# A change to a kernel

A Trainium2 kernel in raw Bass. Each change is traced through the code before it is run; then its result is given, and at the end why.

## The inputs

From the reference program:

~~~python
D_MODEL = 1024
BATCH = 1
SEQ = 256
DEPTH = 1
DEC_BATCH = 8
DEC_SEQ = 16
PAST_LEN = 128
CHUNK = 64
HEAD_DIM = 64
H_A = 8
H_B = 8
D_A = H_A * 2 * HEAD_DIM
D_B = H_B * HEAD_DIM
BAND_CHUNKS = 8
REL_CLIP = 128
Q_BLOCK = 128
SPLITS = [D_A, 2 * D_A, 3 * D_A, 3 * D_A + D_B, 3 * D_A + 2 * D_B, 3 * D_A + 3 * D_B,
          3 * D_A + 3 * D_B + D_MODEL]
N_IN = 3 * D_A + 3 * D_B + 2 * D_MODEL
N_EXPERTS = 64
TOP_K = 8
N_GROUP = 8
TOPK_GROUP = 4
D_EXPERT = 256
ROUTED_SCALE = 2.5
EXPERT_BLOCK = 256
ALPHA = (2 * DEPTH) ** 0.25
BETA = (8 * DEPTH) ** -0.25
LN_EPS = 1e-5
NEG = -1e30
kernel_name = "streaming_diffattn_chunkband_moe_step"
~~~

The reference program's inputs, by name, type and shape:

~~~text
x_prompt: float32 [1, 256, 1024]
x_sample: float32 [8, 16, 1024]
cache_k_diff: float32 [1, 8, 128, 8, 2, 64]
cache_v_diff: float32 [1, 8, 128, 8, 128]
cache_k_band: float32 [1, 8, 128, 8, 64]
cache_v_band: float32 [1, 8, 128, 8, 64]
c_prompt: float32 [1, 1024]
c_sample: float32 [8, 1024]
w_ada: float32 [1, 1024, 6144]
b_ada: float32 [1, 6144]
w_in: float32 [1, 1024, 6656]
b_in: float32 [1, 6656]
lambda_q1: float32 [1, 64]
lambda_k1: float32 [1, 64]
lambda_q2: float32 [1, 64]
lambda_k2: float32 [1, 64]
subln_g: float32 [1, 128]
rel_bias: float32 [1, 8, 257]
p_a: float32 [1, 1024, 1024]
p_b: float32 [1, 512, 1024]
w_out: float32 [1, 1024, 1024]
ln1_g: float32 [1, 1024]
ln1_b: float32 [1, 1024]
w_router: float32 [1, 1024, 64]
e_bias: float32 [1, 64]
w1: float32 [1, 64, 1024, 256]
w3: float32 [1, 64, 1024, 256]
w2: float32 [1, 64, 256, 1024]
ws1: float32 [1, 1024, 256]
ws3: float32 [1, 1024, 256]
ws2: float32 [1, 256, 1024]
ln2_g: float32 [1, 1024]
ln2_b: float32 [1, 1024]
~~~

## The kernel

This version passes the check below. Parts that the changes do not touch are left out, as marked.

~~~python
from contextlib import ExitStack
import concourse.bass as bass
import concourse.mybir as mybir
import numpy as np
ALU = mybir.AluOpType
ACT = mybir.ActivationFunctionType
AX = mybir.AxisListType
F32 = mybir.dt.float32
F16 = mybir.dt.float16
I32 = mybir.dt.int32
U32 = mybir.dt.uint32
F32R = mybir.dt.float32r
P = 128
D = 1024
KD = D // P
SEQ, NSEQ, NF, PAST = 256, 8, 16, 128
NC = 1 + NSEQ
# ... lines 18 to 25 left out
N_IN = 3 * DA + 3 * DB + 2 * D
CW = 512
E, TOPK, NG, TOPG, F = 64, 8, 8, 4, 256
SLOTS = 64
BASE = 32
PAIRS = E // 2
XB = E + (TOK * TOPK - E * (BASE + 1)) // SLOTS
NBLK = PAIRS + XB
ROUTED_SCALE = 2.5
ALPHA = 2.0 ** 0.25
LAM_INIT = 0.2
EPS = 1e-5
SM = HD ** -0.5
PW = 2
WB = 2 * PW
QC = {0: 0, 1: 4, 6: 8}
# ... lines 42 to 47 stand in the diff
        link(dve.bn_stats(stats[:, 6 * i:6 * i + 6], x[:, CW * i:CW * i + CW]))
    link(dve.bn_aggr(mv[:, :], stats[:, :]))
    dve.tensor_scalar(mv[:, 1:2], mv[:, 1:2], EPS, None, ALU.add).then_inc(ln.var_done, 1)
    ln.count += 1
    dve.wait_ge(ln.rstd_done, ln.count)
    link(dve.tensor_scalar(out, x, mv[:, 0:1], rstd[:, 0:1], ALU.subtract, ALU.mult))
def layer_norm_state(t, sb, sem, tag):
    ln = Shared()
    ln.stats, ln.mv, ln.rstd = sb("stats" + tag, [P, 12]), sb("mv" + tag, [P, 2]), sb("rstd" + tag, [P, 1])
    ln.power, ln.count = t.power, 0
    ln.var_done, ln.rstd_done = sem("var_done" + tag), sem("rstd_done" + tag)
    return ln
def rsqrts(pool, ln, *norms):
    for n in norms:
        pool.wait_ge(ln.var_done, n + 1)
# ... lines 63 to 73 left out
def condition_and_project(nc, t, constants):
    PS = t.PS
    with ExitStack() as ctx:
        sb = lambda n, s, d=F32: ctx.enter_context(nc.sbuf_tensor(n, s, d))
        sem = t.phase_semaphore
        NM = 2 * D // CW
# ... lines 80 to 83 left out
        c_rows = spare[0:NC, 2 * NM * P:2 * NM * P + D]
        bias_c = t.obT[:, :, :].rearrange("p k q -> p (k q)")[:, 0:NM * P].rearrange("p (c n) -> p c n", c=NM)
        nT, cT, u_hi, u_lo, w_hi, w_lo = t.hT, t.cT, t.u_hi, t.u_lo, t.w_hi, t.w_lo
# ... lines 87 to 91 left out
        ada += [x[:, :, :].rearrange("p a b -> p (a b)")[:, 0:4 * CW] for x in (t.oaT, t.band_p)]
        ada = [x.rearrange("p (k n) -> p k n", k=4) for x in ada]
        silu_done, ct_mm, ct_zero, ct_done = sem("silu_done"), sem("ct_mm"), sem("ct_zero"), sem("ct_done")
        n_done, nt_mm, nt_ev = sem("n_done"), sem("nt_mm"), sem("nt_ev")
        ada_mm, ada_ev, modt_mm, modt_ev = sem("ada_mm"), sem("ada_ev"), sem("modt_mm"), sem("modt_ev")
        u_done, ut_hi, ut_lo = sem("u_done"), sem("ut_hi"), sem("ut_lo")
        cond_step = sem("cond_dve")
        keys = t.X[:, :, :].rearrange("p n d -> p (n d)").rearrange("p (a n d) -> p a n d", a=2, n=NT)
        b_col = sb("b_col", [P, NU])
        lent = t.hT[:, :, :].rearrange("p k q -> p (k q)")
        b_row = lent[:, 0:2 * CW].rearrange("p (i n) -> p i n", i=2)
        gate = lent[:, 2 * CW:4 * CW].rearrange("p (i n) -> p i n", i=2)
        b_q = lent[:, 4 * CW:4 * CW + 2 * P].rearrange("p (i n) -> p i n", i=2)
        mod_q = lent[:, 5 * CW:5 * CW + 2 * P].rearrange("p (i n) -> p i n", i=2)
# ... lines 106 to 112 stand in the diff
        bin_in = sem("bin_in")
        g_add, g_sig = sem("g_add"), sem("g_sig")
        g_out = [sem(f"g_out{i}") for i in range(2)]
        hi_done, lo_done, half0_mm = sem("hi_done"), sem("lo_done"), sem("half0_mm")
        z_mm, z_ev_act, z_ev_dve = sem("z_mm"), sem("z_ev_act"), sem("z_ev_dve")
        kt_mm, kt_ev, v_out = sem("kt_mm"), sem("kt_ev"), sem("v_out")
        k_out = [sem(f"k_out{i}") for i in range(2)]
        NCH = N_IN // CW
        RC = [c for c in range(NCH) if c not in QC]
        KEYS = list(KC)
        FLIPS = 6
        jobs = [(c, i) for c in range(NCH) for i in range(4 if c in QC else NT)]
        of_chunk = [[n for n, j in enumerate(jobs) if j[0] == c] for c in range(NCH)]
        act_jobs = [n for n, (c, _) in enumerate(jobs) if c in QC]
# ... lines 127 to 134 left out
        def _(sp):
# ... lines 136 to 140 left out
            def load_ada(idx):
                for h in range(2):
                    sp.dma_start(ada[2 * idx + h], half_of(t.w_ada, 2 * ORDER[idx] + h)).then_inc(ada_in[2 * idx + h], 16)
            def load_late_ada(c):
# ... lines 145 to 148 left out
                src = t.w_ada[0].rearrange("(k p) n -> p k n", p=P)[:, :, CW * (A0 + c):CW * (A0 + c) + CW]
                sp.dma_start(wada[0], src[:, 0:6]).then_inc(ada2_in, 16)
                sp.dma_start(wada[1], src[:, 6:8]).then_inc(ada2_in, 16)
                if c == 0:
                    sp.wait_ge(ut_lo, 4)
                for j in range(4):
                    n0 = CW * (A0 + c) + P * j
                    sp.dma_start(b_q[32 * j:32 * j + 32, c % 2], t.b_ada[:, n0:n0 + P].to_broadcast([32, P])).then_inc(ada2_in, 16)
            sp.dma_start(c_rows[0:1, :], t.c_prompt).then_inc(c_in, 16)
            sp.dma_start(c_rows[1:NC, :], t.c_sample).then_inc(c_in, 16)
# ... lines 159 to 163 left out
            load_ada(3)
            with nc.allow_non_contiguous_dma(reason="128 x 12 bias values, one column each"):
                for u0, c0, n in ((0, 0, 8), (8, 3 * DA, 4)):
                    sp.dma_start(b_col[:, u0:u0 + n], t.b_in[0, c0:c0 + P * n].rearrange("(u p) -> p u", p=P)).then_inc(bin_in, 16)
            load_w(2)
            load_w(3)
            load_late_ada(0)
            sp.wait_ge(nt_mm, 6)
            constants.sync_early(sp)
            for c in range(1, NCH):
                if c == 2:
                    constants.sync_late(sp, t.band_p)
                if c not in QC:
                    b = RC.index(c)
# ... lines 178 to 184 stand in the diff
                if c == 1:
                    constants.sync_rev(sp)
        @block.gpsimd
        def _(pool):
            t.build_identity(pool)
            rsqrts(pool, ln, *range(NT))
            pool.wait_ge(nt_mm, 6)
            constants.gpsimd(pool)
            for c in range(NCH):
                if c in KC or c in VC:
                    c0 = KC[c] if c in KC else VC[c]
                    outs = ((t.kdp, t.kds) if c in KC else (t.vdp, t.vds)) if c0 < DA else ((t.kbp, t.kbs) if c in KC else (t.vbp, t.vbs))
                    src = keys[:, KEYS.index(c) % 2] if c in KC else t.V[:, :, c0:c0 + CW]
                    done = k_out[KEYS.index(c) % 2] if c in KC else v_out
                    cols = slice(c0 % DA, c0 % DA + CW)
                    pool.wait_ge(z_ev_dve, 1 + dve_jobs.index(of_chunk[c][-1]))
# ... lines 201 to 213 stand in the diff
        @block.tensor
        def _(pe):
            def condition(idx):
                bank = 4 + idx % 2
                if idx >= 2:
                    pe.wait_ge(ada_ev, idx - 1)
                for h in range(2):
                    pe.wait_ge(ada_in[2 * idx + h], 16)
                    for k in range(4):
                        for j in range(4):
                            mm = pe.matmul(PS[32 * j:32 * j + 32, bank, 0:P], cT[:, 4 * h + k], ada[2 * idx + h][:, k, P * j:P * j + P],
                                           start=h + k == 0, stop=4 * h + k == KD - 1)
                mm.then_inc(ada_mm, 1)
            def turn_mod(idx):
# ... lines 228 to 230 left out
                pe.transpose(PS[:, 6 + idx % 2, 0:P], mod_c[:, idx], t.ident[:, :]).then_inc(modt_mm, 1)
            def transpose_keys(c):
                for i in range(NT):
# ... lines 234 to 237 left out
                    for m in range(4):
                        mm = pe.transpose(PS[:, 6 + n % 2, P * m:P * m + P], keys[:, KEYS.index(c) % 2, i, P * m:P * m + P], t.ident[:, :])
                    mm.then_inc(kt_mm, 1)
            def project(n, h):
# ... lines 242 to 249 left out
                for k in range(4):
                    K = 4 * h + k
                    for part, (u_part, w_part) in enumerate(((0, 0), (0, 1), (1, 0))):
                        w = w_lo[:, g % 2, k] if w_part else w_hi[:, g % 2, k]
                        start, stop = K + part == 0, K == KD - 1 and part == 2
# ... lines 255 to 266 left out
            for k in range(KD):
                mm = pe.transpose(PS[:, 0, NC * k:NC * k + NC], c_rows[:, P * k:P * k + P], t.ident[0:NC, 0:NC])
            mm.then_inc(ct_mm, 1)
            pe.wait_ge(ct_done, 1)
            for n in range(6):
# ... lines 272 to 275 left out
                for k in range(4):
                    mm = pe.transpose(PS[:, n % 4, P * k:P * k + P], t.X[:, tile, P * (4 * half + k):P * (4 * half + k) + P], t.ident[:, :])
# ... lines 278 to 286 left out
            project(2, 0)
            turn_mod(2)
            condition(3)
            turn_mod(3)
            project(3, 0)
            pe.wait_ge(ut_lo, 4)
            for c in range(NCH):
                for h in range(2):
                    if c + h == 0:
                        continue
                    pe.wait_ge(lo_done, 2 * c + h + 1)
                    for n in of_chunk[c]:
                        project(n, h)
                if c == FLIPS:
                    pe.wait_ge(kt_ev, 2 * NT)
# ... lines 302 to 308 stand in the diff
                    for k in range(KD):
                        w = wada[0][:, k] if k < 6 else wada[1][:, k - 6]
                        for m in range(4):
                            mm = pe.matmul(PS[32 * m:32 * m + 32, 5, 0:P], t.cT[:, k], w[:, P * m:P * m + P], start=k == 0, stop=k == KD - 1)
                    mm.then_inc(ada2_mm, 1)
        @block.scalar
        def _(act):
            k_done = [0]
            def hi_part(i):
                if i < 2 * NCH:
                    act.wait_ge(win_in[i % 2], 16 * (i // 2 + 1))
                    if i >= 2:
                        half_used(act, i - 2)
                    act.copy(w_hi[:, i % 2].rearrange("p k n -> p (k n)"), t.raw[:, i % 2].rearrange("p k n -> p (k n)")).then_inc(hi_done, 1)
            def turn_keys(c):
                for i in range(NT):
# ... lines 325 to 327 left out
                    act.copy(t.kT[:, u0:u0 + 4, P * i:P * i + P],
# ... lines 329 to 334 left out
            for j in range(4):
                src = t.b_ada.rearrange("l (c j n) -> l j c n", j=4, n=P)[:, j, 0:NM]
                act.dma_start(bias_c[32 * j:32 * j + 32], src.to_broadcast([32, NM, P])).then_inc(bias_in, 16)
            for n in range(6):
                tile, half = n // 2, n % 2
                act.wait_ge(nt_mm, n + 1)
                act.copy(nT[:, 4 * half:4 * half + 4, P * tile:P * tile + P],
                         PS[:, n % 4].rearrange("p (k q) -> p k q", k=4)).then_inc(nt_ev, 1)
            for half in range(2):
                hi_part(half)
                for m in range(2 * half, 2 * half + 2):
                    act.wait_ge(u_done, m + 1)
                    act.copy(u_hi[:, 2 * m:2 * m + 2], nT[:, 2 * m:2 * m + 2]).then_inc(ut_hi, 1)
# ... lines 348 to 371 left out
        def _(dve):
# ... lines 373 to 384 left out
            def modulate(half):
                ks = slice(4 * half, 4 * half + 4)
                samples = nT[:, ks, 2 * P:3 * P].rearrange("p k (b q) -> p k b q", q=NF)
                each = [mod_T[:, 2 * half + i].rearrange("p (j r) -> p j r", j=4)[:, :, 1:NC].unsqueeze(3).to_broadcast([P, 4, NSEQ, NF])
                        for i in range(2)]
                link(dve.tensor_tensor(samples, samples, each[0], ALU.mult))
                dve.tensor_tensor(samples, samples, each[1], ALU.add)
                for j in range(4):
                    prompt = nT[:, 4 * half + j, 0:2 * P]
                    ins = dve.tensor_scalar(prompt, prompt, mod_T[:, 2 * half, 32 * j:32 * j + 1],
                                            mod_T[:, 2 * half + 1, 32 * j:32 * j + 1], ALU.mult, ALU.add)
                    if j % 2:
                        ins.then_inc(u_done, 1)
                for m in range(2 * half, 2 * half + 2):
                    dve.wait_ge(ut_hi, m + 1)
# ... lines 400 to 406 stand in the diff
                    dve.tensor_tensor(mod_q[:, c % 2], PS[:, 5, 0:P], b_q[:, c % 2], ALU.add).then_inc(ada2_ev, 1)
            dve.memset(cT[:, :, :], 0.0).then_inc(ct_zero, 1)
            dve.wait_ge(ct_zero, 1)
            dve.wait_ge(ct_mm, 1)
            dve.tensor_copy(cT[:, :, 0:NC], PS[:, 0, 0:KD * NC].rearrange("p (k r) -> p k r", k=KD)).then_inc(ct_done, 1)
            for n in range(NT):
                dve.wait_ge(x_in[n], 16)
                layer_norm(dve, link, ln, t.X[:, n], t.X[:, n])
                dve.sem_inc(n_done, 1)
            dve.wait_ge(bias_in, 64)
            dve.wait_ge(nt_ev, 6)
            for half in range(2):
                mod_rows(2 * half)
                lo_part(half)
# ... lines 421 to 424 left out
            for c in range(NCH):
# ... lines 426 to 440 left out
                for n in of_chunk[c]:
# ... lines 442 to 453 left out
                    dst = keys[:, KEYS.index(c) % 2, i] if c in KC else t.V[:, i, VC[c]:VC[c] + CW]
                    dve.tensor_tensor(dst, PS[:, n % 5], b_row[:, b % 2], ALU.add).then_inc(z_ev_dve, 1)
def attention_constants(t, sb, sb_early):
    sem = t.phase_semaphore
# ... lines 458 to 475 left out
    PS = t.PS
# ... lines 477 to 479 left out
    def sync_early(sp):
        sp.dma_start(table[:, :], t.rel_bias[0]).then_inc(table_in, 16)
        for i, v in enumerate((t.lq1, t.lk1, t.lq2, t.lk2)):
            sp.dma_start(lamv[:, i], v.to_broadcast([P, HD])).then_inc(lam_in, 16)
        sp.dma_start(t.sub_g[:, :], t.subln_g.to_broadcast([P, 2 * HD])).then_inc(g_in, 16)
# ... lines 485 to 511 left out
    def vector_early(dve):
# ... lines 513 to 518 left out
        dve.tensor_copy(rev[:, 0:P - 1], table[:, 2 * CLIP:2 * CLIP + 1].to_broadcast([HB, P - 1]))
        dve.tensor_copy(rev[:, P - 1:NR], table[:, ::-1]).then_inc(rev_done, 1)
        dve.wait_ge(t.ident_done, 2)
        dve.tensor_copy(flip[:, :], t.ident[:, ::-1])
        dve.tensor_copy(flip16[:, :].rearrange("p (h q) -> p h q", q=NF),
                        t.ident[:, :].rearrange("p (h q) -> p h q", q=NF)[:, :, ::-1]).then_inc(flip_done, 1)
# ... lines 525 to 543 left out
        idv = t.ident[:, :].rearrange("p (i j q) -> p i j q", i=4, j=2)
# ... lines 545 to 567 left out
def attention_prompt(nc, t):
    PS = t.PS
    GR = [(tile, g) for tile in range(2) for g in range(6)]
    with ExitStack() as ctx:
        sb = lambda n, s, d=F32: ctx.enter_context(nc.sbuf_tensor(n, s, d))
        sem = t.phase_semaphore
        L = sb("L", [P, 2, 2, 2, 256])
        mx = sb("mx", [P, 2, 4])
        lsum = sb("lsum", [P, 2, 4])
        A = sb("A", [P, 2, 4, 256])
        AT = sb("AT", [P, 2, 8, P])
        O = sb("O", [P, 2, DA])
        OBt = sb("OBt", [P, 2, DB])
        sq = sb("sq", [P, DA])
        ss = sb("ss", [P, HA])
        sc_mm, lg_done, exp_done, a_done = sem("sc_mm"), sem("lg_done"), sem("exp_done"), sem("a_done")
        at_mm, at_ev, pv_mm, o_done, o_norm, ot_mm, ot_ev = (sem(x) for x in
# ... lines 585 to 602 stand in the diff
            def scores(n):
                tile, g = GR[n]
                S = P * (tile + 1)
                if n >= 2:
                    pe.wait_ge(lg_done, n - 1)
                for hh in range(2):
                    for j in range(2):
                        rows, u = heads(g, j, hh)
                        mm = pe.matmul(PS[:, 6 * (n % 2) + j, 256 * hh:256 * hh + S], t.qT[rows, u, P * tile:P * tile + P],
                                       t.kT[rows, u, 0:S], start=True, stop=True)
                mm.then_inc(sc_mm, 1)
            def turn(n):
                tile, g = GR[n]
                pe.wait_ge(a_done, n + 1)
                if n >= 1:
                    pe.wait_ge(at_ev, n)
                for m in range(nmat(tile, g)):
                    hd, st = m // (tile + 1), m % (tile + 1)
                    mm = pe.transpose(PS[:, 2 + m // 4, P * (m % 4):P * (m % 4) + P], A[:, n % 2, hd, P * st:P * st + P], t.ident[:, :])
                mm.then_inc(at_mm, 1)
            def values(n):
                tile, g = GR[n]
                pe.wait_ge(at_ev, n + 1)
                if n >= 1:
                    pe.wait_ge(o_done, n)
                for hd in range(2 if g < 4 else 4):
                    for st in range(tile + 1):
                        if g < 4:
                            v = t.V[:, st, P * (2 * g + hd):P * (2 * g + hd) + P]
                            o = PS[:, 4, P * hd:P * hd + P]
                        else:
                            h = 4 * (g - 4) + hd
                            v = t.V[:, st, DA + HD * h:DA + HD * h + HD]
# ... lines 636 to 641 stand in the diff
                        pe.wait_ge(o_done, 6 * tile + 6)
                    else:
                        pe.wait_ge(o_norm, tile + 1)
                    if tile == 0 and n:
# ... lines 646 to 659 stand in the diff
                    values(n - 2)
                if n == 12:
                    turn_out(0)
            turn_out(1)
        @block.vector
        def _(dve):
            link = make_link(dve, dve_step)
            def logits(n):
                tile, g = GR[n]
                S, x0 = P * (tile + 1), P * (1 - tile)
                dve.wait_ge(sc_mm, n + 1)
                if n >= 2:
                    dve.wait_ge(a_done, n - 1)
                for j in range(2):
# ... lines 674 to 694 left out
                            link(ins)
                else:
                    for m in range(4):
                        ins = dve.tensor_scalar(A[:, n % 2, m, 0:S], L[:, n % 2, m % 2, m // 2, 0:S],
                                                lsum[:, n % 2, 2 * (m % 2) + m // 2:2 * (m % 2) + m // 2 + 1], None, ALU.mult)
                ins.then_inc(a_done, 1)
            def squares(tile):
                dve.wait_ge(o_done, 6 * tile + 4)
                link(dve.tensor_tensor(sq[:, :], O[:, tile], O[:, tile], ALU.mult))
                link(dve.tensor_reduce(ss[:, :], sq[:, :].rearrange("p (h e) -> p h e", h=HA), AX.X, ALU.add))
                dve.tensor_scalar(ss[:, :], ss[:, :], 1.0 / P, EPS, ALU.mult, ALU.add).then_inc(ms_done, 1)
            def normalise(tile):
                dve.wait_ge(rms_done, tile + 1)
                o3 = O[:, tile].rearrange("p (h e) -> p h e", h=HA)
# ... lines 709 to 723 stand in the diff
        def _(act):
            def out_turned(tile):
# ... lines 726 to 732 stand in the diff
                    S = P * (tile + 1)
                    act.wait_ge(lg_done, n + 1)
                    for j in range(2):
                        for hh in range(2):
                            r = L[:, n % 2, j, hh, 0:S]
                            ins = act.activation(r, r, ACT.Exp, bias=mx[:, n % 2, 2 * j + hh:2 * j + hh + 1],
                                                 accum_out=lsum[:, n % 2, 2 * j + hh:2 * j + hh + 1])
                    ins.then_inc(exp_done, 1)
                if 1 <= n <= len(GR):
                    tile, g = GR[n - 1]
                    act.wait_ge(at_mm, n)
                    if n >= 3:
                        act.wait_ge(pv_mm, n - 2)
                    m = nmat(tile, g)
                    act.copy(AT[:, (n - 1) % 2, 0:m].rearrange("p m q -> p (m q)"),
                             PS[:, 2:4].rearrange("p b x -> p (b x)")[:, 0:P * m]).then_inc(at_ev, 1)
                if n >= 2:
                    tile, g = GR[n - 2]
                    act.wait_ge(pv_mm, n - 1)
                    dst = O[:, tile, 256 * g:256 * g + 256] if g < 4 else OBt[:, tile, 256 * (g - 4):256 * (g - 4) + 256]
                    act.copy(dst, PS[:, 4, 0:256]).then_inc(o_done, 1)
# ... lines 754 to 756 left out
def attention_sample(nc, t):
    PS = t.PS
    SW = PAST + NF
    with ExitStack() as ctx:
        sb = lambda n, s, d=F32: ctx.enter_context(nc.sbuf_tensor(n, s, d))
        sem = t.phase_semaphore
# ... lines 763 to 801 left out
        def _(pe):
            def turn_cache(b, groups=range(3)):
                pe.wait_ge(kcache_in[b % 2], 32 * (b // 2 + 1))
                for g in groups:
# ... lines 806 to 808 left out
                    for i in range(4):
                        mm = pe.transpose(PS[:, n % 2, P * i:P * i + P], kc[:, b % 2, 4 * g + i], t.ident[:, :])
# ... lines 811 to 824 left out
            def turn_p(b):
# ... lines 826 to 828 left out
                for m in range(6):
                    src = Ls[:, b % 2, m // 2, 0:PAST] if m % 2 == 0 else Pn[:, b % 2, m // 2]
                    mm = pe.transpose(PS[:, 3 + m // 4, P * (m % 4):P * (m % 4) + P], src, t.ident[:, :])
# ... lines 832 to 857 left out
            for n in range(2):
                for i in range(4):
                    mm = pe.transpose(PS[:, n, P * i:P * i + P], Os[:, 2, 4 * n + i], t.ident[:, :])
# ... lines 861 to 868 left out
            for n in range(2):
                for i in range(4):
                    mm = pe.transpose(PS[:, n, P * i:P * i + P], On[:, 4 * n + i], t.ident[:, :])
                mm.then_inc(sot_mm, 1)
        @block.scalar
        def _(act):
            def keys(b):
                for g in range(3):
# ... lines 877 to 880 left out
                    act.copy(kcT[:, 4 * g:4 * g + 4].rearrange("p u s -> p (u s)"), PS[:, n % 2]).then_inc(kct_ev, 1)
# ... lines 882 to 890 left out
            for b in range(NSEQ):
# ... lines 892 to 894 left out
                act.copy(PT[:, :, :].rearrange("p m s -> p (m s)"), PS[:, 3:5].rearrange("p b x -> p (b x)")[:, 0:6 * P]).then_inc(pt_ev, 1)
# ... lines 896 to 899 left out
            for n in range(2):
                act.wait_ge(sot_mm, n + 1)
                ob = t.obT[:, :, 256 + 64 * n:320 + 64 * n].rearrange("p i (b q) -> p b i q", q=NF)
                src = PS[:, n].rearrange("p (b i j q) -> p b i j q", b=4, i=4, j=2)
                for b in range(4):
                    for j in range(2):
                        rows = slice(64 * j, 64 * j + 64)
                        ins = act.copy(ob[rows, b], src[rows, b, :, j])
                ins.then_inc(sot_ev, 1)
            for n in range(2):
                act.wait_ge(join_mm, n + 1)
                act.copy(On[:, 4 * n:4 * n + 4].rearrange("p b e -> p (b e)"), PS[:, 2 + n]).then_inc(join_ev, 1)
            for n in range(2):
                act.wait_ge(sot_mm, 3 + n)
                act.copy(t.oaT[:, :, 256 + 64 * n:320 + 64 * n].rearrange("p u (b q) -> p u b q", q=NF),
                         PS[:, n].rearrange("p (b u q) -> p u b q", b=4, u=HA))
        @block.vector
        def _(dve):
# ... lines 918 to 940 left out
            for b in range(NSEQ):
# ... lines 942 to 949 left out
                dve.tensor_tensor(Os[:, :, b], PS[:, 5, 0:3 * P].rearrange("p (g e) -> p g e", g=3),
                                  sums[:, b % 2].unsqueeze(2).to_broadcast([P, 3, P]), ALU.mult).then_inc(os_done, 1)
# ... lines 952 to 956 left out
            link(dve.tensor_tensor(On[:, :, :], On[:, :, :], sss[:, :].unsqueeze(2).to_broadcast([P, NSEQ, P]), ALU.mult))
            dve.tensor_tensor(On[:, :, :], On[:, :, :], t.sub_g[:, :].unsqueeze(1).to_broadcast([P, NSEQ, P]),
                              ALU.mult).then_inc(on_done, 1)
def projection_out(nc, t):
    PS = t.PS
    with ExitStack() as ctx:
        sb = lambda n, s, d=F32: ctx.enter_context(nc.sbuf_tensor(n, s, d))
        sem = t.phase_semaphore
        M = sb("M", [P, NT, D])
        MT = sb("MT", [P, KD, TOK])
        U2 = sb("U2", [P, NT, D])
        Wa = sb("Wa", [P, 2, KD, CW])
# ... lines 969 to 971 left out
        gate1, shift2, scale2 = sb("gate1", [P, 2, D]), sb("shift2", [P, 2, D]), sb("scale2", [P, 2, D])
        ln1 = sb("ln1", [P, 2, D])
# ... lines 974 to 988 left out
        def _(sp):
# ... lines 990 to 1005 left out
            sp.dma_start(ln1[:, 0], t.ln1_g.to_broadcast([P, D])).then_inc(vec_in, 16)
            sp.dma_start(ln1[:, 1], t.ln1_b.to_broadcast([P, D])).then_inc(vec_in, 16)
            t.load_mod(sp, shift2, 3, vec_in)
            t.load_mod(sp, scale2, 4, vec_in)
            sp.dma_start(t.wr[:, :, :], t.w_router[0].rearrange("(p k) e -> p k e", k=KD)).then_inc(t.wr_in, 16)
            sp.dma_start(r.ebias[:, :], t.e_bias.to_broadcast([P, E])).then_inc(r.eb_in, 16)
            sp.dma_start(r.ws13[:, :, 0], t.ws1[0].rearrange("(p k) n -> p k n", k=KD)).then_inc(r.ws_in, 16)
            sp.dma_start(r.ws13[:, :, 1], t.ws3[0].rearrange("(p k) n -> p k n", k=KD)).then_inc(r.ws_in, 16)
# ... lines 1014 to 1025 left out
        def _(pe):
            def project(m):
# ... lines 1028 to 1032 left out
                for k in range(KD):
                    if k == 4:
                        pe.wait_ge(wa2_in[c], 16)
                    pe.matmul(PS[:, 2 * (m % 2)], t.oaT[:, k, q], Wa[:, c, k], start=k == 0, stop=k == KD - 1)
# ... lines 1037 to 1040 left out
            def turn(n):
                pe.wait_ge(m_ev, NT + 1 + n)
                for half in range(2):
# ... lines 1044 to 1046 left out
                    for k in range(4):
                        mm = pe.transpose(PS[:, 4 + j % 2, P * k:P * k + P], M[:, n, P * (4 * half + k):P * (4 * half + k) + P], t.ident[:, :])
                    mm.then_inc(mt_mm, 1)
            def out(n):
# ... lines 1051 to 1055 left out
                for c in range(2):
                    pe.wait_ge(wa_in[c], 32)
                    pe.wait_ge(wa2_in[c], 32)
                    for k in range(KD):
                        mm = pe.matmul(PS[:, 2 * (n % 2) + c], MT[:, k, P * n:P * n + P], Wa[:, c, k], start=k == 0, stop=k == KD - 1)
                mm.then_inc(y_mm, 1)
            def turn_u2(n):
                pe.wait_ge(u2_done, n + 1)
                for half in range(2):
# ... lines 1065 to 1067 left out
                    for k in range(4):
                        mm = pe.transpose(PS[:, 4 + j % 2, P * k:P * k + P], U2[:, n, P * (4 * half + k):P * (4 * half + k) + P], t.ident[:, :])
# ... lines 1070 to 1078 left out
            def route(n):
                pe.wait_ge(u2t_ev, 2 * n + 2)
                for k in range(KD):
                    mm = pe.matmul(PS[:, 6, E * n:E * n + E], t.hT[:, k, P * n:P * n + P], wr[:, k], start=k == 0, stop=k == KD - 1)
# ... lines 1083 to 1103 left out
        def _(act):
            def turned(mm, ev, dst, j):
                act.wait_ge(mm, j + 1)
                act.copy(dst[:, 4 * (j % 2):4 * (j % 2) + 4, P * (j // 2):P * (j // 2) + P],
# ... lines 1108 to 1110 left out
            for n in range(NT):
# ... lines 1112 to 1116 left out
                act.copy(r.sc_placed[:, n].rearrange("p (q s) -> p q s", s=WB),
                         r.sc[:, n].rearrange("p (s q) -> p q s", s=WB)).then_inc(r.placed_done, 1)
        @block.vector
        def _(dve):
# ... lines 1121 to 1148 left out
            for n in range(NT):
# ... lines 1150 to 1163 left out
                dve.scalar_tensor_tensor(U2[:, n].rearrange("r (k p) -> r p k", k=KD), m.rearrange("r (p k) -> r p k", k=KD),
                                         lns[1].rstd[:, 0:1], shift2[:, n // 2].rearrange("r (p k) -> r p k", k=KD),
                                         ALU.mult, ALU.add).then_inc(u2_done, 1)
SHARED_B = (7, 4, 5)
def shared_up(pe, t, n):
    for k in range(KD):
        mm = pe.matmul(t.PS[:, SHARED_B[n]], t.hT[:, k, P * n:P * n + P], t.router.ws13[:, k].rearrange("p j n -> p (j n)"),
                       start=k == 0, stop=k == KD - 1)
    mm.then_inc(t.router.s_mm, 1)
def router_state(sb):
    r = Shared()
    r.ws13, r.ebias = sb("ws13", [P, KD, 2, F]), sb("ebias", [P, E])
# ... lines 1176 to 1196 left out
def routing(nc, t):
    PS = t.PS
    with ExitStack() as ctx:
        sb = lambda n, s, d=F32: ctx.enter_context(nc.sbuf_tensor(n, s, d))
        sem = t.phase_semaphore
        r = t.router
        ws2, ws2_in = sb("ws2_sb", [P, 2, D]), sem("ws2_in")
# ... lines 1204 to 1234 left out
        def _(pe):
# ... lines 1236 to 1241 left out
            def shared_down(n):
# ... lines 1243 to 1245 left out
                for j in range(2):
                    mm = pe.transpose(PS[:, 6, P * j:P * j + P], sh_h[:, n, P * j:P * j + P], t.ident[:, :])
# ... lines 1248 to 1274 left out
        def _(act):
# ... lines 1276 to 1280 left out
            for n in range(NT):
# ... lines 1282 to 1284 left out
                act.copy(sh_T[:, n % 2].rearrange("p j q -> p (j q)"), PS[:, 6, 0:2 * P]).then_inc(st_ev, 1)
                act.wait_ge(sy_mm, n + 1)
                for c in range(2):
                    ins = act.copy(t.acc[:, n, CW * c:CW * c + CW], PS[:, 4 + 3 * c])
                ins.then_inc(sy_ev, 1)
        @block.vector
        def _(dve):
# ... lines 1292 to 1297 left out
            def choose(first, last):
# ... lines 1299 to 1301 left out
                link(dve.tensor_tensor(b, sc[:, tiles], ebias[:, :].unsqueeze(1).to_broadcast([P, count, E]), ALU.add))
# ... lines 1303 to 1308 left out
                mine = gs[:, tiles].unsqueeze(3).to_broadcast(all4)
                other = gs[:, tiles].unsqueeze(2).to_broadcast(all4)
                lower = r.tie[:, :, :].unsqueeze(1).to_broadcast(all4)
# ... lines 1312 to 1320 left out
                drop = gn[:, tiles].rearrange("p n g -> p (n g)").unsqueeze(2).to_broadcast([P, count * NG, 8])
# ... lines 1322 to 1329 left out
                for n in range(first, last):
                    ins = dve.tensor_tensor(oh[:, n], r.at_place[:, :].unsqueeze(1).to_broadcast([P, TOPK, E]),
                                            i8f[:, n].unsqueeze(2).to_broadcast([P, TOPK, E]), ALU.is_equal)
# ... lines 1333 to 1336 left out
            def weights():
                dve.wait_ge(r.placed_done, NT)
                for n in range(NT):
                    ins = dve.tensor_tensor(tmp[:, n], oh[:, n], r.sc_placed[:, n].unsqueeze(1).to_broadcast([P, TOPK, E]), ALU.mult)
# ... lines 1341 to 1345 left out
                link(dve.tensor_tensor(t.wts[:, :, :], t.wts[:, :, :], wsum[:, :].unsqueeze(2).to_broadcast([P, NT, TOPK]), ALU.mult))
# ... lines 1347 to 1362 left out
            dve.tensor_tensor(code2[:, :, :], ranks, r.io_b[:, :].unsqueeze(1).to_broadcast(wide), ALU.add)
            link(dve.scalar_tensor_tensor(code[:, :, :], ranks, float(BASE), base[:, :].unsqueeze(1).to_broadcast(wide), ALU.is_ge, ALU.mult))
            link(dve.tensor_tensor(code[:, :, :], code[:, :, :], code2[:, :, :], ALU.add))
            for n in range(NT):
                ins = dve.tensor_tensor(tmp[:, n], oh[:, n], code[:, n].unsqueeze(1).to_broadcast([P, TOPK, E]), ALU.mult)
# ... lines 1368 to 1375 left out
            for n in range(NT):
                if n >= 2:
                    dve.wait_ge(list_mm, n - 1)
                dve.tensor_tensor(SL[:, n % 2], r.io_m[:, :].unsqueeze(1).to_broadcast([P, TOPK, P]),
                                  sf[:, n].unsqueeze(2).to_broadcast([P, TOPK, P]), ALU.is_equal)
# ... lines 1381 to 1394 left out
def experts(nc, t):
    PS = t.PS
    XT_B, UP_B, HT_B, Y_B, XH_B, XY_B = 0, 1, 4, 5, 6, 7
    with ExitStack() as ctx:
        sb = lambda n, s, d=F32: ctx.enter_context(nc.sbuf_tensor(n, s, d))
        sem = t.phase_semaphore
        XG = t.hT[:, :, :].rearrange("p k q -> p (k q)")[0:SLOTS, 0:2 * D].rearrange("p (i d) -> p i d", i=2)
        XGo = t.hT[:, :, :].rearrange("p k q -> p (k q)")[0:SLOTS, 2 * D:3 * D]
        XT, XTo = sb("XT", [P, PW, KD, SLOTS]), sb("XTo", [P, KD, SLOTS])
# ... lines 1404 to 1420 left out
        diag, vec = [sb(f"diag{n}", [P, TOPK - OWN[n], P]) for n in range(NT)], sb("vec", [P, 4, D])
# ... lines 1422 to 1451 left out
        def _(sp):
# ... lines 1453 to 1465 left out
            sp.dma_start(vec[:, 2], t.ln2_g.to_broadcast([P, D])).then_inc(vec_in, 16)
            sp.dma_start(vec[:, 3], t.ln2_b.to_broadcast([P, D])).then_inc(vec_in, 16)
# ... lines 1468 to 1485 left out
        def _(pool):
            def fetch(dst, places, done):
                pool.indirect_dma_start(dst, None, t.h_dram, bass.IndirectOffsetOnAxis(ap=places, axis=0),
# ... lines 1489 to 1537 left out
        def _(pe):
            def turn(n, i, it):
# ... lines 1540 to 1542 left out
                for k in range(KD):
                    mm = pe.transpose(PS[:, XT_B, SLOTS * k:SLOTS * k + SLOTS], XG[:, i, P * k:P * k + P], t.ident[0:SLOTS, 0:SLOTS])
                mm.then_inc(xt_mm, 1)
            def up(n, i, it):
# ... lines 1547 to 1550 left out
                for k in range(KD):
                    for h in range(2):
                        for c in range(2):
                            mm = pe.matmul(PS[64 * h + 32 * c:64 * h + 32 * c + 32, UP_B + i, 0:F], XT[:, i, k, 32 * c:32 * c + 32],
                                           t.W13[:, 2 * i + c, h, k], start=k == 0, stop=k == KD - 1)
                mm.then_inc(h_mm, 1)
            def turn_extra():
                for k in range(KD):
                    mm = pe.transpose(PS[:, 3, SLOTS * k:SLOTS * k + SLOTS], XGo[:, P * k:P * k + P], t.ident[0:SLOTS, 0:SLOTS])
                mm.then_inc(o_xt, 1)
            def extra_block(slot, it):
                def step(g):
                    pe.wait_ge(o_xe, g + 1)
                    stand_alone(pe)
                    for k in range(KD):
                        for h in range(2):
                            mm = pe.matmul(PS[64 * h:64 * h + 64, XH_B, 0:F], XTo[:, k], t.W13[:, slot, h, k], start=k == 0, stop=k == KD - 1)
# ... lines 1568 to 1573 left out
                    for j in range(2):
                        mm = pe.transpose(PS[:, HT_B, SLOTS * j:SLOTS * j + SLOTS], hido[:, P * j:P * j + P], t.ident[0:SLOTS, 0:SLOTS])
# ... lines 1576 to 1585 left out
            def body(n, i, it, fixed):
# ... lines 1587 to 1595 left out
                for j in range(2):
                    mm = pe.transpose(PS[:, HT_B, SLOTS * j:SLOTS * j + SLOTS], hid[:, i, P * j:P * j + P], t.ident[0:SLOTS, 0:SLOTS])
# ... lines 1598 to 1623 left out
        def _(act):
            def evict(n, i):
                act.wait_ge(xt_mm, n + 1)
                once_above(act, h_mm, n - PW + 1)
                act.copy(XT[:, i].rearrange("p k s -> p (k s)"), PS[:, XT_B]).then_inc(xt_ev, 1)
# ... lines 1629 to 1632 left out
            def turned_extra(count):
                act.wait_ge(o_xt, count)
                act.copy(XTo[:, :, :].rearrange("p k s -> p (k s)"), PS[:, 3]).then_inc(o_xe, 1)
# ... lines 1636 to 1653 left out
        def _(dve):
# ... lines 1655 to 1682 left out
            for n in range(NT):
                for k in range(OWN[n], TOPK):
                    ins = dve.tensor_scalar(diag[n][:, k - OWN[n]], t.ident[:, :], t.wts[:, n, k:k + 1], None, ALU.mult)
# ... lines 1686 to 1697 left out
            for n in range(NT):
# ... lines 1699 to 1718 left out
                parts = [slice(0, D)] if n < NT - 1 else [slice(CW * h, CW * h + CW) for h in range(2)]
                for cols in parts:
                    dve.scalar_tensor_tensor(a[:, cols], a[:, cols], lns[n].rstd[:, 0:1], vec[:, 3, cols], ALU.mult, ALU.add).then_inc(y_done, 1)
INS = ["x_prompt", "x_sample", "cache_k_diff", "cache_v_diff", "cache_k_band", "cache_v_band", "c_prompt",
       "c_sample", "w_ada", "b_ada", "w_in", "b_in", "lambda_q1", "lambda_k1", "lambda_q2", "lambda_k2",
       "subln_g", "rel_bias", "p_a", "p_b", "w_out", "ln1_g", "ln1_b", "w_router", "e_bias", "w1", "w3", "w2",
       "ws1", "ws3", "ws2", "ln2_g", "ln2_b"]
OUTS = [("y_prompt", (1, SEQ, D)), ("y_sample", (NSEQ, NF, D)),
# ... lines 1727 to 1732 left out
def streaming_layer(nc, a, o):
    t = Shared()
    t.x_prompt, t.x_sample, t.c_prompt, t.c_sample = a["x_prompt"], a["x_sample"], a["c_prompt"], a["c_sample"]
    t.w_ada, t.b_ada, t.w_in, t.b_in = a["w_ada"], a["b_ada"], a["w_in"], a["b_in"]
# ... lines 1737 to 1745 left out
    t.w1v = a["w1"].rearrange("l e (p k) n -> (l e) p k n", k=KD)
    t.w3v = a["w3"].rearrange("l e (p k) n -> (l e) p k n", k=KD)
# ... lines 1748 to 1758 left out
    t.mod = nc.dram_tensor("mod", (1 + NSEQ, 6 * D), F32, kind="Internal").ap()
    t.rev_dram = nc.dram_tensor("rev_table", (HB, 3 * CLIP), F32, kind="Internal").ap()
    t.gates = nc.dram_tensor("gates", (len(GC), TOK, CW), F32, kind="Internal").ap()
    t.h_dram = nc.dram_tensor("h_rows", (TOK, D), F32, kind="Internal").ap()
    t.y_dram = nc.dram_tensor("expert_rows", (TOK * TOPK * 2, CW), F32, kind="Internal").ap()
    with ExitStack() as ctx:
        t.PS = ctx.enter_context(nc.psum_tensor("PS", [P, 8, CW], F32))
        used = []
        def scoped(scope, name, shape, dtype=F32):
            used.append(name)
            return scope.enter_context(nc.sbuf_tensor(f"{name}_{len(used)}", shape, dtype))
        t.power = scoped(ctx, "power", [P, 2 * NSEQ])
        t.ident = scoped(ctx, "ident", [P, P])
        t.X = scoped(ctx, "X", [P, NT, D])
        t.wr = scoped(ctx, "wr", [P, KD, E])
        t.hT = scoped(ctx, "hT", [P, KD, TOK])
# ... lines 1775 to 1786 left out
        def build_identity(pool):
            pool.memset(t.power[:, :], -0.5)
            pool.memset(t.ident[:, :], 0.0).then_inc(t.ident_done, 1)
            pool.wait_ge(t.ident_done, 1)
            pool.affine_select(out=t.ident[:, :], in_=t.ident[:, :], compare_op=ALU.not_equal, fill=1.0, base=0,
                               pattern=[[-1, P]], channel_multiplier=1).then_inc(t.ident_done, 1)
        t.build_identity = build_identity
        def load_mod_of(sp, dst, g, part, s):
            if g == 0:
                src = t.mod[0:1, D * part:D * part + D].to_broadcast([P, D])
            else:
                src = bass.AP(t.mod.tensor, 6 * D + D * part, [[6 * D, NSEQ], [0, NF], [1, D]])
            sp.dma_start(dst[:, g], src).then_inc(s, 16)
        def load_mod(sp, dst, part, s):
            for g in range(2):
                load_mod_of(sp, dst, g, part, s)
        t.load_mod_of = load_mod_of
        t.load_mod = load_mod
        t.oaT = scoped(ctx, "oaT", [P, HA, TOK])
        t.obT = scoped(ctx, "obT", [P, 4, TOK])
        if True:
            with ExitStack() as attention:
                t.qT = scoped(attention, "qT", [P, NU, TOK])
                t.kT = scoped(attention, "kT", [P, NU, TOK])
                t.V = scoped(attention, "V", [P, NT, DA + DB])
                t.alibi_p = scoped(attention, "alibi_p", [P, HA, 256])
                t.band_p = scoped(attention, "band_p", [P, HB, 256])
                t.sbias = scoped(attention, "sbias", [P, 3, PAST + NF])
# ... lines 1815 to 1825 stand in the diff
                        size = shape[1] * (shape[2] if len(shape) > 2 else 1)
                        part = x_words[0:shape[0], taken[0]:taken[0] + size]
                        taken[0] += size
                        part = part if dtype == F32 else part.bitcast(dtype)
                        return part.rearrange("p (a b) -> p a b", a=shape[1]) if len(shape) > 2 else part
                    constants = attention_constants(t, lambda name, shape, dtype=F32: scoped(scope, name, shape, dtype), of_x)
                    condition_and_project(nc, t, constants)
                t.kc = scoped(attention, "kc", [P, 2, NU, P])
                t.kcache_in = [phase_semaphore(f"kcache_in{i}") for i in range(2)]
                attention_prompt(nc, t)
                attention_sample(nc, t)
            recycle()
            t.wr_in = phase_semaphore("wr_in")
            t.router = router_state(lambda n, shape, d=F32: scoped(ctx, n, shape, d))
            router_signals(t.router, phase_semaphore)
            projection_out(nc, t)
        t.acc = t.oaT[:, :, :].rearrange("p u q -> p (u q)").rearrange("p (n d) -> p n d", n=NT)
        t.wts = scoped(ctx, "wts", [P, NT, TOPK])
        t.tokens = scoped(ctx, "tokens", [SLOTS, NBLK + 2], I32)
        t.dest = scoped(ctx, "dest", [P, NBLK], I32)
        t.ov = scoped(ctx, "ov", [1, E + 1], I32)
        with ExitStack() as scope:
            t.W13 = scoped(scope, "W13", [P, WB, 2, KD, F])
            t.W2 = scoped(scope, "W2", [P, WB, 2, D])
# ... lines 1850 to 1865 left out
~~~

## The check

Each version is built for the chip and then run in the instruction-level simulator with its race detector on. The run must end, and the outputs must be finite and agree with the reference within bounds. A version can fail by a data race, a semaphore race, a deadlock, NaN or inf, wrong values, a read of memory that it has not written, or a refusal by the build. The simulator fills memory that was never written with NaN and refuses most reads of bytes that still belong to an earlier tile. The race detector takes semaphore waits and drains, with what follows from them, as order. Queue order serves between TensorE's matmuls and transposes, except in the row-tile case below; on another engine it does not order a compute instruction's write after an earlier compute instruction's read, whatever the distance. It also counts as data races, when nothing orders them, two engines on one PSUM bank and 32-partition quadrant, reads included; two matmuls from different row tiles of one tiling mode into one bank and quadrant; and two Pool instructions in which different Q7 cores both read or both write the same 16 partitions, the cores being counted from each operand's start partition. A wait on an engine's compute instruction covers its earlier compute instructions. Most reads of SBUF or PSUM bytes last written under another tensor's name are refused, padding included.

## Change 1, to the kernel above

~~~diff
--- before.py
+++ after.py
@@ -42,6 +42,7 @@
 KC = {2: 0, 3: 512, 7: 1024}
 VC = {4: 0, 5: 512, 8: 1024}
 GC = (9, 10, 11, 12)
+MOD_Z, MOD_N = 2, 8
 def layer_norm(dve, link, ln, out, x):
     stats, mv, rstd = ln.stats, ln.mv, ln.rstd
     for i in range(2):
@@ -106,7 +107,7 @@
         win_in = [sem(f"win_in{i}") for i in range(2)]
         wada = (t.oaT[:, :, :].rearrange("p k q -> p (k q)").rearrange("p (k n) -> p k n", n=CW),
                 t.obT[:, :, :].rearrange("p k q -> p (k q)")[:, 0:2 * CW].rearrange("p (k n) -> p k n", n=CW))
-        A0, NA = 2 * D // CW, 4 * D // CW
+        A0 = 2 * D // CW
         ada2_in, ada2_mm, ada2_ev = sem("ada2_in"), sem("ada2_mm"), sem("ada2_ev")
         mod_out = [sem(f"mod2_out{i}") for i in range(2)]
         brow_in = [sem(f"brow_in{i}") for i in range(2)]
@@ -178,7 +179,7 @@
                     if b >= 2:
                         sp.wait_ge(z_ev_dve, NT * (b - 1))
                     sp.dma_start(b_row[:, b % 2], t.b_in[:, CW * c:CW * c + CW].to_broadcast([P, CW])).then_inc(brow_in[b % 2], 16)
-                if c < NA:
+                if c < MOD_Z:
                     load_late_ada(c)
                 load_w(2 * c + 2)
                 load_w(2 * c + 3)
@@ -201,13 +202,13 @@
                     for n in range(2):
                         pool.dma_start(outs[0][P * n:P * n + P, cols], src[:, n]).then_inc(done, 16)
                     pool.dma_start(outs[1][:, cols], src[:, 2]).then_inc(done, 16)
-                if c < NA:
+                if c < MOD_Z:
                     pool.wait_ge(ada2_ev, c + 1)
                     for j in range(4):
                         n0 = CW * (A0 + c) + P * j
                         pool.dma_start(t.mod[:, n0:n0 + P], mod_q[32 * j:32 * j + NC, c % 2]).then_inc(mod_out[c % 2], 16)
             for i in range(2):
-                pool.wait_ge(mod_out[i], 64 * (NA // 2))
+                pool.wait_ge(mod_out[i], 64 * (MOD_Z // 2))
             pool.wait_ge(k_out[0], 96)
             pool.wait_ge(k_out[1], 48)
             pool.wait_ge(v_out, 16 * NT * len(VC))
@@ -302,7 +303,7 @@
                     constants.tensor(pe, t.band_p)
                 if c - 1 in KC:
                     transpose_keys(c - 1)
-                if c < NA:
+                if c < MOD_Z:
                     pe.wait_ge(ada2_in, 96 * (c + 1))
                     if c:
                         pe.wait_ge(ada2_ev, c)
@@ -400,7 +401,7 @@
                     by_tile = lambda x: x[:, 2 * m:2 * m + 2].rearrange("p k (n q) -> p n k q", n=NT)
                     dve.tensor_tensor(u_lo[:, :, 2 * m:2 * m + 2], by_tile(nT), by_tile(u_hi).bitcast(F32), ALU.subtract).then_inc(ut_lo, 1)
             def late_mod(c):
-                if c < NA:
+                if c < MOD_Z:
                     dve.wait_ge(ada2_mm, c + 1)
                     if c >= 2:
                         dve.wait_ge(mod_out[c % 2], 64 * (c // 2))
@@ -585,18 +586,44 @@
             ("at_mm", "at_ev", "pv_mm", "o_done", "o_norm", "ot_mm", "ot_ev"))
         dve_step = sem("prompt_dve")
         ms_done, rms_done = sem("ms_done"), sem("rms_done")
+        LATE = list(range(MOD_Z, MOD_N))
+        wada, b_q, mod_q = sb("wada", [P, 2, KD, CW]), sb("b_late", [P, 2, P]), sb("mod_late", [P, 2, P])
+        late_in, late_mm, late_ev = [sem(f"late_in{i}") for i in range(2)], sem("late_mm"), sem("late_ev")
+        late_out = [sem(f"late_out{i}") for i in range(2)]
+        column_of = lambda m: 2 * D + CW * LATE[m]
         block = ctx.enter_context(nc.Block())
         def heads(g, j, hh):
             return (slice(64 * j, 64 * j + 64), 2 * g + hh)
         @block.sync
         def _(sp):
+            def load_late(m):
+                if m >= 2:
+                    sp.wait_ge(late_ev, m - 1)
+                src = t.w_ada[0].rearrange("(k p) n -> p k n", p=P)[:, :, column_of(m):column_of(m) + CW]
+                sp.dma_start(wada[:, m % 2], src).then_inc(late_in[m % 2], 16)
+                for j in range(4):
+                    n0 = column_of(m) + P * j
+                    sp.dma_start(b_q[32 * j:32 * j + 32, m % 2], t.b_ada[:, n0:n0 + P].to_broadcast([32, P])).then_inc(late_in[m % 2], 16)
+            load_late(0)
+            load_late(1)
             for b in range(2):
                 load_key_cache(sp, t, b)
+            for m in range(2, len(LATE)):
+                load_late(m)
         @block.gpsimd
         def _(pool):
+            def late_rows(ms):
+                for m in ms:
+                    pool.wait_ge(late_ev, m + 1)
+                    for j in range(4):
+                        n0 = column_of(m) + P * j
+                        pool.dma_start(t.mod[:, n0:n0 + P], mod_q[32 * j:32 * j + NC, m % 2]).then_inc(late_out[m % 2], 16)
             for tile in range(2):
+                late_rows(range(2) if tile == 0 else range(2, len(LATE)))
                 pool.wait_ge(ms_done, tile + 1)
                 pool.tensor_tensor(ss[:, :], ss[:, :], t.power[:, 0:HA], ALU.pow).then_inc(rms_done, 1)
+            for i in range(2):
+                pool.wait_ge(late_out[i], 64 * len(LATE) // 2)
         nmat = lambda tile, g: (2 if g < 4 else 4) * (tile + 1)
         @block.tensor
         def _(pe):
@@ -636,6 +663,18 @@
                             o = PS[:, 4, HD * hd:HD * hd + HD]
                         mm = pe.matmul(o, AT[:, n % 2, hd * (tile + 1) + st], v, start=st == 0, stop=st == tile)
                 mm.then_inc(pv_mm, 1)
+            def late_part(i):
+                m, h = i // 2, i % 2
+                if h == 0:
+                    pe.wait_ge(late_in[m % 2], 80 * (m // 2 + 1))
+                    if m >= 2:
+                        pe.wait_ge(late_ev, m - 1)
+                for k in range(4 * h, 4 * h + 4):
+                    for j in range(4):
+                        mm = pe.matmul(PS[32 * j:32 * j + 32, 5, P * (m % 2):P * (m % 2) + P], t.cT[:, k], wada[:, m % 2, k, P * j:P * j + P],
+                                       start=k == 0, stop=k == KD - 1)
+                if h:
+                    mm.then_inc(late_mm, 1)
             def turn_out(tile):
                 for n, b in enumerate((0, 1, 2) if tile == 0 else (2, 0, 1)):
                     if b == 2:
@@ -646,14 +685,17 @@
                         pe.wait_ge(ot_ev, n)
                     if tile == 1 and n == 0:
                         pe.wait_ge(ot_ev, 3)
+                        pe.wait_ge(late_ev, len(LATE))
                     for m in range(4):
                         src = O[:, tile, P * (4 * b + m):P * (4 * b + m) + P] if b < 2 else OBt[:, tile, P * m:P * m + P]
-                        mm = pe.transpose(PS[:, 5 + n * tile, P * m:P * m + P], src, t.ident[:, :])
+                        mm = pe.transpose(PS[:, 5 + n if tile else 0, P * m:P * m + P], src, t.ident[:, :])
                     mm.then_inc(ot_mm, 1)
             scores(0)
             for n in range(len(GR) + 2):
                 if n + 1 < len(GR):
                     scores(n + 1)
+                if 0 <= n - 1 < 2 * len(LATE):
+                    late_part(n - 1)
                 if 1 <= n <= len(GR):
                     turn(n - 1)
                 if n >= 2:
@@ -709,15 +751,23 @@
                 link(dve.tensor_tensor(o3, o3, ss[:, :].unsqueeze(2).to_broadcast([P, HA, P]), ALU.mult))
                 dve.wait_ge(o_done, 6 * tile + 6)
                 dve.tensor_tensor(o3, o3, t.sub_g[:, :].unsqueeze(1).to_broadcast([P, HA, P]), ALU.mult).then_inc(o_norm, 1)
+            def late_rows(m):
+                dve.wait_ge(late_mm, m + 1)
+                if m >= 2:
+                    dve.wait_ge(late_out[m % 2], 64 * (m // 2))
+                dve.tensor_tensor(mod_q[:, m % 2], PS[:, 5, P * (m % 2):P * (m % 2) + P], b_q[:, m % 2], ALU.add).then_inc(late_ev, 1)
             for n in range(len(GR) + 1):
                 if n < len(GR):
                     logits(n)
                 if n >= 1:
                     weights(n - 1)
+                if n >= 3 and n % 2:
+                    late_rows((n - 3) // 2)
                 if n == 8:
                     squares(0)
                 if n == 10:
                     normalise(0)
+            late_rows(len(LATE) - 1)
             squares(1)
             normalise(1)
         @block.scalar
@@ -726,7 +776,7 @@
                 for n, b in enumerate((0, 1, 2) if tile == 0 else (2, 0, 1)):
                     act.wait_ge(ot_mm, 3 * tile + n + 1)
                     dst = t.oaT[:, 4 * b:4 * b + 4] if b < 2 else t.obT[:, :]
-                    act.copy(dst[:, :, P * tile:P * tile + P], PS[:, 5 + n * tile].rearrange("p (k q) -> p k q", k=4)).then_inc(ot_ev, 1)
+                    act.copy(dst[:, :, P * tile:P * tile + P], PS[:, 5 + n if tile else 0].rearrange("p (k q) -> p k q", k=4)).then_inc(ot_ev, 1)
             for n in range(len(GR) + 2):
                 if n < len(GR):
                     tile, g = GR[n]
@@ -1815,11 +1865,11 @@
                 t.sub_g = scoped(attention, "sub_g", [P, 2 * HD])
                 t.neg_lam = scoped(attention, "neg_lam", [P, 1])
                 t.join = scoped(attention, "join", [P, 64])
+                t.cT = scoped(attention, "cT", [P, KD, 32])
                 with ExitStack() as scope:
                     t.raw = scoped(scope, "raw", [P, 2, 4, CW])
                     t.u_hi = scoped(scope, "u_hi", [P, KD, TOK], F32R)
                     t.u_lo = scoped(scope, "u_lo", [P, NT, KD, P], F32R)
-                    t.cT = scoped(scope, "cT", [P, KD, 32])
                     t.w_hi, t.w_lo = scoped(scope, "w_hi", [P, 2, 4, CW], F32R), scoped(scope, "w_lo", [P, 2, 4, CW], F32R)
                     x_words, taken = t.X[:, :, :].rearrange("p n d -> p (n d)"), [0]
                     def of_x(name, shape, dtype=F32):
~~~

### Trace

1. Hunks in order.
- `MOD_Z, MOD_N = 2, 8` is added.
- `NA` is dropped and `A0` stays 4.
- The sync, gpsimd, tensor and vector parts of the late modulation in the first phase are cut from `c < NA` (8) to `c < MOD_Z` (2). The final wait becomes 64 * 1 per `mod_out`.
- The prompt phase gains `wada` [P,2,8,512], `b_late`, `mod_late`, and semaphores `late_in` (2), `late_mm`, `late_ev`, `late_out` (2).
- Sync gains `load_late`, gpsimd gains `late_rows`, and tensor gains `late_part` into PSUM bank 5.
- `turn_out(0)` moves from bank 5 to bank 0, with the ScalarE copy moved to match.
- Vector gains `late_rows`.
- `t.cT` moves out to the attention scope.

2. Column coverage. The first phase does c = 0, 1, at columns 512*(4+c), so 2048 to 3071. `column_of(m)` = 2048 + 512*(2+m) for m = 0..5, so 3072 to 6143. Together they cover parts 2 to 5 of `t.mod` once each, and their readers (`load_mod` in later phases) come after.

3. First-phase counts. `mod_out[0]` gets 4 * 16 = 64 from c=0, and `mod_out[1]` gets 64 from c=1. The wait 64 * (2 // 2) = 64 meets both. `c >= 2` in `late_mod` is never reached. The counts agree.

4. `t.cT`. It is zeroed whole by `dve.memset(cT[:, :, :], 0.0)` and columns 0:9 are filled under the same tensor name. The allocation now outlives the inner scope, so the prompt phase reads written bytes. M = 32 and K = 128, so there is one row tile and column tile j lands at partition 32j. The operands are legal.

5. Space in the prompt phase, bytes per partition.
- Outer: power 64, ident 512, X 12288, wr 2048, hT 12288, oaT 12288, obT 6144 = 45632.
- Attention: qT, kT, V 3 * 18432 = 55296; alibi_p and band_p 16384; sbias 1728; sub_g 512; neg_lam 4; join 256; cT 1024; kc 12288 = 87492.
- Prompt: L, A, AT, O 4 * 8192 = 32768; OBt and sq 8192; small ones 96; wada 32768; b_late and mod_late 2048 = 75872.
- Total: 208996.

The Trainium skill's SBUF page gives about 208 KiB usable, about 212,800 bytes. That leaves about 3,800, less whatever lines 1775 to 1786 allocate. Those lines are left out, so a small risk of refusal remains.

6. `late_in` counts. Each m adds 16 + 4 * 16 = 80. PE waits `80 * (m // 2 + 1)`: 80 for m=0,1, 160 for m=2,3, 240 for m=4,5. `load_late(m)` for m >= 2 waits `late_ev >= m - 1`, so rows m-2 are finished. That follows `late_mm`, hence the PE reads of `wada`, and PE's own `late_in` wait. Neither buffers nor counts mix. Bias rows are covered too, since the 80 includes them and DVE comes after `late_mm`.

7. `late_out` and the gpsimd order. Could the DVE hang on pool? Pool sends m=0,1, then waits `ms_done` 1 from `squares(0)` at DVE n=8. DVE `late_rows(2)` at n=7 needs `late_out[0] >= 64`, which m=0 supplies. `late_rows(3)` at n=9 needs `late_out[1] >= 64`, supplied by m=1. `late_rows(4)` at n=11 needs 128 from m=2, which pool issues after `squares(0)` and its pow. `normalise(0)` at n=10 gets `rms_done` before pool touches m=2. The last wait is 64*6//2 = 192 = 3 * 64. No cycle appears.

8. PE against DVE progress. PE part 4 (m=2) at n=5 waits `late_ev >= 1`, given by DVE n=3, whose `logits(3)` needs `sc_mm` 4 from PE n=2. PE m=5 at n=11 waits `late_ev >= 4`, given by DVE n=9. `turn_out(1)` waits `late_ev` 6, which DVE signals before `squares(1)`. All can be met.

9. Bank 0 for `turn_out(0)`. `scores` uses banks 0,1 on even n and 6,7 on odd n. At PE n=12 the last use of bank 0 is `scores(10)`, and `turn(11)` waited `a_done` 12, later than DVE's read in `logits(10)`. Successive transposes wait `ot_ev`. `turn_out(1)` starts in bank 5 after `late_ev` 6. This move is ordered.

10. Bank 5 between PE and DVE. Both parities share it: `PS[32 * j:32 * j + 32, 5, P * (m % 2):...]`. The columns are disjoint, but the bank and all four quadrants are the same. PE waits only `if m >= 2: pe.wait_ge(late_ev, m - 1)`, which says rows m-2 are read. Is the read of rows m-1 ordered before PE writes m?

11. First case, m=1. PE writes it in `late_part(2)` at n=3 with no `late_ev` wait. `late_mm` reached 1 at PE n=2. DVE runs `late_rows(0)` at n=3, after `logits(3)` and `weights(2)`. PE waits already met before `late_part(2)`:
- `scores(4)`: `lg_done >= 3`, so `logits(2)`, DVE n=2;
- `turn(1)`: `a_done >= 2`, so `weights(1)`, DVE n=2;
- `values(0)`: `at_ev >= 1`.

None reaches `late_rows(0)`. In the other direction, that read waits `late_mm >= 1`, `sc_mm >= 4` and `exp_done` for group 2, all from before `late_part(2)`. The write and the read are unordered.

12. Middle case, m=3. `late_part(6)` at n=7 waits `late_ev >= 2`, rows 1. `scores(8)` gives `lg_done >= 7`, DVE n=6. `late_rows(2)` is at DVE n=7. The same gap. Last case m=5 at n=11: `late_ev >= 4` leaves rows 4 (DVE n=11) open. The pattern repeats on each m from 1.

13. Does the column split excuse it? The PSUM page of the Trainium skill says a TensorE write and a VectorE access on one bank and quadrant collide even at disjoint columns. The stated check counts it as a data race.

14. Accumulation bits: m+1's start clears bits of finished m only, so values are sound. Weighing: the build risk rests on a margin of nearly 4 KB with unseen lines. The unordered bank 5 access between `late_part(2)` and `late_rows(0)` is certain from printed waits. The forecast is a data race on PSUM bank 5, met at the second late chunk.

Verdict before the run: it fails with a data race (chance of passing: 4 in 100).

### Result

The version failed with a data race.

~~~text
PsumBankConflict: PSUM bank conflict (core 0): DVE READ(PS) and the earlier PE WRITE(PS) both use PSUM bank 5, partitions 0-31, and nothing orders them: the earlier instruction is PE instruction #1348 and engine DVE is only synchronized with PE instructions through #1327.
Prior Instruction I-2314 :  PE Matmult out=[dt.float32@PS_set+2688:[[4096, 32], [1, 128]]] in=[dt.float32@wada_set+5632:[[8192, 128], [1, 128]], dt.float32@cT_17_set+96:[[256, 128], [1, 32]]] start_tensor_calc=False stop_tensor_calc=False tile_size=(128, 32) tile_position=(0, 0) 
Current Instruction I-2745 : DVE TensorTensor wait:S[late_mm]>=1 out=[dt.float32@mod_late_set:[[256, 128], [1, 128]]] in=[dt.float32@PS_set+2560:[[4096, 128], [1, 128]], dt.float32@b_late_set:[[256, 128], [1, 128]]] op=AluOpType.add  update:S[late_ev]++1
~~~

## Trying a fix

Steps 10 to 12 found it. PE #1348, I-2314, writes `PS_set+2688` (bank 5, column 128) from `wada_set+5632`: `late_part(2)`, m=1, k=3, j=0. I-2745 is `late_rows(0)` reading `PS_set+2560`. Each chunk must wait for all earlier reads: `late_ev >= m`.

~~~diff
--- before.py
+++ after.py
@@ -668,6 +668,6 @@
                 if h == 0:
                     pe.wait_ge(late_in[m % 2], 80 * (m // 2 + 1))
-                    if m >= 2:
-                        pe.wait_ge(late_ev, m - 1)
+                    if m >= 1:
+                        pe.wait_ge(late_ev, m)
                 for k in range(4 * h, 4 * h + 4):
                     for j in range(4):
~~~

Each read of bank 5 now lies between the `late_mm` of its chunk and the next chunk's first matmul, for m=1 to 5. The new risk is a deadlock: PE at n=2m+1 waits for DVE `late_rows(m-1)` at the same n. That needs `scores(2m+1)`, `late_part(2m-1)` and earlier ScalarE and pool work, all issued before. No count or allocation changes, so only a hidden later fault weighs against it. Chance of passing: 90 in 100.

The patched version passed the check.

The pass confirms that the added wait removes the bank conflict and brings no deadlock in the simulator; the patched version was not run on a chip. The patch cures the fault. It gives up the overlap of chunk m's matmuls with the read of chunk m-1, which one shared bank cannot allow. The whole change is kept, and the alternating columns no longer buy any overlap. The printed code shows no other place to mend.

## Why change 1 failed

The deciding rule, from the stated check and the Trainium skill's PSUM page, is bank plus 32-partition quadrant, reads included. Before the change, `if c: pe.wait_ge(ada2_ev, c)` held each late chunk behind the previous chunk's read.

A chip would be at risk too: that page measured TensorE writes against VectorE reads raising `PSUM_COLLISION`, with readers mostly getting wrong data. This kernel on a chip: not run.

The trace in hindsight. The forecast before the first run was right. Steps 10 and 11 decided it: the wait covers only rows m-2, and the listed PE waits stop at DVE n=2. Step 13 supplied the bank rule.

Step 5 rested on left-out lines for its margin of about 3,800 bytes; the simulator run shows that the build accepted the version. The patched version keeps the two-slot loads, the pool order and the bank 0 move, so its pass under the check supports steps 6 to 9.

To carry over. When matmul chains take turns on different columns of one PSUM bank while another engine evacuates them, check that some wait orders the read of the preceding chain's columns before the next chain's first write to the same 32-partition quadrants. Ordering only the read of the columns that the chain reuses is not enough.
